# A change to a kernel

A Trainium2 kernel in Tile. Each change is traced through the code before it is run; then its result is given, and at the end why.

## The inputs

From the reference program:

~~~python
D_MODEL = 1024
BATCH = 1
SEQ = 1024
DEPTH = 1
DEC_BATCH = 1
DEC_SEQ = 64
PAST_LEN = 512
CHUNK = 64
QBLK = 128
D_MIX = D_MODEL
N_MIXERS = 4
G_WIDTH = D_MIX // N_MIXERS
HEAD_DIM = 64
N_HEADS = G_WIDTH // HEAD_DIM
CONV_W = 31
N_MEM = 256
MEM_HEADS = 4
MEM_HEAD_DIM = D_MODEL // MEM_HEADS
D_FF = 4 * D_MODEL
EPS = 1e-6
NEG_BIG = -1e30
SPLIT_SIZES = (G_WIDTH, G_WIDTH, G_WIDTH, G_WIDTH, G_WIDTH, N_HEADS, G_WIDTH, G_WIDTH, G_WIDTH, G_WIDTH, G_WIDTH, G_WIDTH, G_WIDTH)
P_IN = 12 * G_WIDTH + N_HEADS
kernel_name = 'hybrid_streaming_encoder_step'
_first_inputs = setup_inputs
_narrow_inputs = setup_inputs
~~~

The reference program's inputs, by name, type and shape:

~~~text
x_prompt: float32 [1, 1024, 1024]
x_sample: float32 [1, 64, 1024]
mem_prompt: float32 [1, 256, 1024]
cache_conv: float32 [1, 1, 30, 256]
cache_fox_k: float32 [1, 1, 512, 4, 64]
cache_fox_v: float32 [1, 1, 512, 4, 64]
cache_fox_logf: float32 [1, 1, 512, 4]
state_hgrn: float32 [1, 1, 4, 64, 64]
cache_sb_k: float32 [1, 1, 512, 4, 64]
cache_sb_v: float32 [1, 1, 512, 4, 64]
cache_mem_k: float32 [1, 1, 256, 4, 256]
cache_mem_v: float32 [1, 1, 256, 4, 256]
norm_mix: float32 [1, 1024]
w_in: float32 [1, 1024, 3076]
b_fox_f: float32 [1, 4]
conv_w: float32 [1, 31, 256]
conv_b: float32 [1, 256]
conv_ln_g: float32 [1, 256]
conv_ln_b: float32 [1, 256]
hgrn_lb: float32 [1, 256]
hgrn_norm: float32 [1, 64]
w_out: float32 [1, 1024, 1024]
norm_mem: float32 [1, 1024]
w_mq: float32 [1, 1024, 1024]
w_mk: float32 [1, 1024, 1024]
w_mv: float32 [1, 1024, 1024]
w_mo: float32 [1, 1024, 1024]
norm_ffn: float32 [1, 1024]
w_up: float32 [1, 1024, 4096]
w_down: float32 [1, 4096, 1024]
norm_final: float32 [1024]
~~~

## The kernel

This version passes the check below. Parts that the changes do not touch are left out, as marked.

~~~python
from contextlib import ExitStack
import concourse.bass as bass
import concourse.tile as tile
from concourse import mybir
from concourse._compat import with_exitstack
from concourse.masks import make_identity
F32 = mybir.dt.float32
F32R = mybir.dt.float32r
BF16 = mybir.dt.bfloat16
U8 = mybir.dt.uint8
AF = mybir.ActivationFunctionType
ALU = mybir.AluOpType
PSUM = bass.MemoryType.PSUM
DRAM = bass.MemoryType.DRAM
P = 128
D = 1024
KD = D // P
SP = 1024
SS = 64
T = SP + SS
# ... lines 21 to 23 left out
HD = 64
# ... lines 25 to 33 left out
PROJ_ORDER = "sb0 h0 sb1 ff cv fox0 h1 fox1 kv".split()
# ... lines 35 to 39 left out
def kernel_body(ctx: ExitStack, tc: tile.TileContext, *args):
    nc = tc.nc
    (x_prompt, x_sample, mem_prompt, cache_conv, cache_fox_k, cache_fox_v, cache_fox_logf,
     state_hgrn, cache_sb_k, cache_sb_v, cache_mem_k, cache_mem_v,
     norm_mix, w_in, b_fox_f, conv_w, conv_b, conv_ln_g, conv_ln_b, hgrn_lb, hgrn_norm,
     w_out, norm_mem, w_mq, w_mk, w_mv, w_mo, norm_ffn, w_up, w_down, norm_final) = args[:31]
# ... lines 46 to 49 left out
    w_in, w_out, w_mq, w_mk, w_mv, w_mo = w_in[0], w_out[0], w_mq[0], w_mk[0], w_mv[0], w_mo[0]
    w_up, w_down = w_up[0], w_down[0]
# ... lines 52 to 55 left out
    def act(out, in_, func, **kw):
        nc.scalar.activation(out=out, in_=in_, func=func, **kw)
    V, Q = nc.vector, nc.gpsimd
    nc.scalar.preload_act_table_set("natural_log_exp_and_others")
    const = ctx.enter_context(tc.tile_pool(name="const", bufs=1))
# ... lines 61 to 63 left out
    V.tensor_copy(out=ident_bf, in_=ident)
# ... lines 65 to 70 left out
    def causal(name, strict):
        m = const.tile([P, P], BF16, name=name)
        Q.memset(m, 0.0)
        Q.affine_select(out=m, in_=m, compare_op=ALU.is_ge, fill=NEG, base=-1 if strict else 0,
                        pattern=[[-1, P]], channel_multiplier=1)
        m2 = const.tile([P, SS], BF16, name=name + "2")
        Q.memset(m2, 0.0)
        for o in (0, 64):
            Q.affine_select(out=m2[o:o + 64], in_=m2[o:o + 64], compare_op=ALU.is_ge, fill=NEG,
# ... lines 80 to 85 left out
    for m in LEVELS[1:]:
        nb = 64 // m
        f = const.tile([P, nb], F32, name=f"lf{m}", tag="lvlf", bufs=1)
        Q.memset(f, 1.0)
        Q.affine_select(out=f, in_=f, compare_op=ALU.is_ge, fill=0.0, base=0,
                        pattern=[[-2 * m, nb]], channel_multiplier=1)
        Q.affine_select(out=f, in_=f, compare_op=ALU.is_ge, fill=0.0, base=m - 1,
                        pattern=[[2 * m, nb]], channel_multiplier=-1)
        u = const.tile([P, nb], U8, name=f"lu{m}")
        Q.tensor_copy(out=u, in_=f)
        lvl[m] = u
    def gain(src, name, queue=Q):
        t = const.tile([P, KD], F32, name=name)
        queue.dma_start(out=t, in_=src.rearrange("(k p) -> p k", p=P))
        return t
    g_mix = gain(norm_mix[0], "g_mix", nc.sync)
    g_mem = gain(norm_mem[0], "g_mem")
    g_ffn = gain(norm_ffn[0], "g_ffn")
    cvec = const.tile([P, 3, 2], F32, name="cvec")
    for j, v in enumerate((conv_b, conv_ln_g, conv_ln_b)):
        Q.dma_start(out=cvec[:, j, :], in_=v[0].rearrange("(k p) -> p k", p=P))
    hnorm = const.tile([P, 1], F32, name="hnorm")
    for o in (0, 64):
# ... lines 109 to 119 stand in the diff
        V.tensor_tensor(out=t, in0=y, in1=y, op=ALU.mult)
        V.scalar_tensor_tensor(out=t, in0=t, scalar=-0.5, in1=v, op0=ALU.mult, op1=ALU.mult)
        V.scalar_tensor_tensor(out=y, in0=t, scalar=1.5, in1=y, op0=ALU.add, op1=ALU.mult)
        return y
    def softplus_tail(out, z):
        act(out, z, AF.Abs)
        act(out, out, AF.Exp, scale=-1.0)
        act(out, out, AF.Ln, bias=1.0)
    def sigmoid(out, z):
        softplus_tail(out, z)
        V.scalar_tensor_tensor(out=out, in0=z, scalar=0.0, in1=out, op0=ALU.min, op1=ALU.subtract)
        act(out, out, AF.Exp)
    def split(hi, lo, src):
        act(hi, src, AF.Copy)
        V.tensor_tensor(out=lo, in0=src, in1=hi.bitcast(F32), op=ALU.subtract)
    wp = ctx.enter_context(tc.tile_pool(name="wp", bufs=2))
    early = {}
    def fetch_w(src, r0, kt, c0, cols=P):
        raw = wp.tile([P, KD, P], F32, name="wr", tag="wr")[:, :kt, :cols]
        nc.sync.dma_start(out=raw, in_=src[r0:r0 + kt * P, c0:c0 + cols].rearrange("(k p) c -> p k c", p=P))
        return raw
    def load_w(src, r0, kt, c0, dst=None):
        raw = early.pop(c0) if src is w_in and c0 in early else fetch_w(src, r0, kt, c0)
        hi, lo = dst or (wp.tile([P, KD, P], F32R, name=nm, tag=nm) for nm in ("wh", "wl"))
        split(hi[:, :kt], lo[:, :kt], raw)
        return hi, lo
    def mm3(ps, w, a, kt=KD, group=0):
        prio = tc.cur_priority
        for k in range(kt):
# ... lines 149 to 153 left out
            mm(ps, w[1][:, k], ah, False, k == kt - 1)
            if group and k % group == group - 1:
                tc.cur_priority = prio
    dram = ctx.enter_context(tc.tile_pool(name="dram", bufs=1, space=DRAM))
    xT_d = dram.tile([P, KD, T], F32, name="xT_d")
    pj_d = dram.tile([12, P, T], F32, name="pj_d")
    mkT_d = dram.tile([KD, P, NMEM], F32, name="mkT_d")
    mix_d = dram.tile([KD, P, T], F32, name="mix_d")
    x2_d = dram.tile([KD, P, T], F32, name="x2_d")
    hid_d = dram.tile([DFF // (2 * P), 7, P, 576], F32, name="hid_d")
    TT = [(i * P, P) for i in range(SP // P)] + [(SP, SS)]
    CH = [(0, 512), (512, 256), (768, 320)]
    GR = ((0, 512, [(0, 512)]), (512, 576, [(0, 320), (320, 256)]))
    pools = [ctx.enter_context(tc.tile_pool(name="ap", bufs=16))]
    mx = ExitStack()
    hx_ = mx.enter_context(tc.tile_pool(name="hx", bufs=16))
    def pair(which):
        return [pools[which].tile([P, 576], F32R, name="ap", tag="ap") for _ in range(2)]
    def pair0():
        return [hx_.tile([P, 512], F32R, name="hx", tag="hx") for _ in range(2)]
    hx = [[pair0() for _ in range(KD)], [pair(0) for _ in range(KD)]]
    def h_at(k, t0, n):
        g = 0 if t0 < 512 else 1
        t0 -= GR[g][0]
        return hx[g][k][0][:, t0:t0 + n], hx[g][k][1][:, t0:t0 + n]
    ps_mm = mx.enter_context(tc.tile_pool(name="ps_mm", bufs=2, space=PSUM))
    att = mx.enter_context(tc.tile_pool(name="att", bufs=2))
    wk = mx.enter_context(tc.tile_pool(name="wk", bufs=2))
    rb = wk.tile([P, T], F32, name="rb", tag="rb", bufs=1)
    with ExitStack() as pa:
        xa = pa.enter_context(tc.tile_pool(name="xa", bufs=1))
        ps_a = pa.enter_context(tc.tile_pool(name="ps_a", bufs=4, space=PSUM))
        ss = xa.tile([P, 9], F32, name="ss")
        V.memset(ss, 0.0)
        junk = att.tile([P, 2, D], BF16, name="junk", tag="vn")
        xt = []
        for i, (t0, n) in enumerate(TT):
            xt.append((att.tile([P, T], F32, name=f"xt{i}", tag=("vn", "qT")[i - 7])[:, :D] if i >= 7 else
                       xa.tile([P, D], F32, name=f"xt{i}")))
            nc.sync.dma_start(out=xt[i][:n], in_=x_prompt[t0:t0 + n] if i < 8 else x_sample)
            if i in (3, 6):
                c = (C_SK, C_SV)[i // 3 - 1]
                early[c] = fetch_w(w_in, 0, KD, c)
        def stats(c0, cn, tiles):
            for i in tiles:
                n = TT[i][1]
                if i % 2:
                    V.tensor_tensor_reduce(out=junk[:n, 1], in0=xt[i][:n], in1=xt[i][:n], scale=1.0, scalar=0.0,
                                           op0=ALU.mult, op1=ALU.add, accum_out=ss[:n, i:i + 1])
                else:
                    act(junk[:n, 0], xt[i][:n], AF.Square, accum_out=ss[:n, i:i + 1])
            r = rstd_chain(xa, len(tiles), ss[:, tiles[0]:tiles[0] + len(tiles)], "ra", scale=1.0 / D)
            pr = ps_a.tile([P, 512], F32, name="pr", tag="pr", bufs=1)
            for j, i in enumerate(tiles):
                n = TT[i][1]
                dg = xa.tile([P, P], F32, name="dg", tag="dg", bufs=2)
                V.tensor_scalar(out=dg[:n, :n], in0=ident[:n, :n], scalar1=r[:n, j:j + 1], scalar2=None, op0=ALU.mult)
                mm(pr[:, j * P:j * P + n], ones[:n], dg[:n, :n], True, True)
            act(rb[:, c0:c0 + cn], pr[:, :cn], AF.Copy)
        for c0, cn in CH:
            tiles = [i for i, (t0, n) in enumerate(TT) if c0 <= t0 < c0 + cn]
            for k in range(KD):
                px = ps_a.tile([P, 512], F32, name="px", tag="px")
                for i in tiles:
                    t0, n = TT[i]
                    nc.tensor.transpose(px[:, t0 - c0:t0 - c0 + n], xt[i][:n, k * P:(k + 1) * P], ident[:n, :n])
                hi, lo = h_at(k, c0, cn)
                act(hi, px[:, :cn], AF.Identity, scale=g_mix[:, k:k + 1])
                V.scalar_tensor_tensor(out=lo, in0=px[:, :cn], scalar=g_mix[:, k:k + 1], in1=hi.bitcast(F32),
                                       op0=ALU.mult, op1=ALU.subtract)
                xs = xa.tile([P, 512], F32, name="xs", tag="xs", bufs=4)
                if k % 2:
                    V.tensor_copy(out=xs[:, :cn], in_=px[:, :cn])
                else:
                    act(xs[:, :cn], px[:, :cn], AF.Copy)
                nc.sync.dma_start(out=xT_d[:, k, c0:c0 + cn], in_=xs[:, :cn])
            stats(c0, cn, tiles)
    ps_zl = mx.enter_context(tc.tile_pool(name="ps_zl", bufs=1, space=PSUM))
    ps_zs = mx.enter_context(tc.tile_pool(name="ps_zs", bufs=1, space=PSUM))
    ps_tr = mx.enter_context(tc.tile_pool(name="ps_tr", bufs=1, space=PSUM))
    ps_hg = mx.enter_context(tc.tile_pool(name="ps_hg", bufs=1, space=PSUM))
    ps_cv = mx.enter_context(tc.tile_pool(name="ps_cv", bufs=1, space=PSUM))
    hc = mx.enter_context(tc.tile_pool(name="hc", bufs=1))
# ... lines 237 to 248 left out
    def project(c0, sink, src=w_in, moving=h_at, chunks=CH):
        together([(c0, sink)], src, moving, chunks)
    def products(work):
        ps = ps_mm.tile([P, 512], F32, name="pm", tag="mm")
# ... lines 253 to 261 left out
    def together(parts, src=w_in, moving=h_at, chunks=CH):
        ws = [load_w(src, 0, KD, c0) for c0, _ in parts]
        for j, (t0, n) in enumerate(chunks):
            for w, (_, sink) in zip(ws, parts):
                ps = products(lambda ps: mm3(ps[:, :n], w, lambda k: moving(k, t0, n), group=4))
                hand_over(sink(ps[:, :n], j))
    def project_narrow(c0, cols, sink):
        w = fetch_w(w_in, 0, KD, c0, cols)
        for j, (t0, n) in enumerate(CH):
            def work(ps):
                for part in range(2):
                    for k in range(KD):
                        c = 32 * (k % 4)
                        mm(ps[c:c + cols, :n], w[:, k], h_at(k, t0, n)[part].bitcast(F32), part == 0 and k < 4,
# ... lines 276 to 278 left out
    def natural(src, j, out_p, out_s, cs, keep=None):
        t0, n = CH[j]
        i0, nf = t0 // P, n // P
        ps = ps_mm.tile([P, 4, P], F32, name="pn", tag="mm")
# ... lines 283 to 320 left out
        for src, out in ((w_mk, mk_p), (w_mv, mv_p)):
# ... lines 322 to 333 left out
    held = []
    tiles = {}
# ... lines 336 to 363 left out
        tiles[kind, hp] = qT, kT, vn
# ... lines 365 to 370 left out
    def halves(t):
        return t[:, :PAST], t[:, PAST:]
# ... lines 373 to 378 left out
        ps = ps_tr.tile([P, 4, P], F32, name="pc", tag="tr")
# ... lines 380 to 388 left out
        V.scalar_tensor_tensor(out=v, in0=z1, scalar=0.0, in1=v, op0=ALU.min, op1=ALU.subtract)
        V.tensor_tensor_scan(out=v[:, ::-1], data0=z[:, n - 1:0:-1], data1=v[:, ::-1], initial=-NEG,
                             op0=ALU.add, op1=ALU.subtract)
        act(v, v, AF.Exp, scale=-1.0)
# ... lines 393 to 395 left out
        V.tensor_reduce(out=mxv[:, 0:1], in_=z, axis=mybir.AxisListType.X, op=ALU.max, negate=True)
        p = score_buf("fp")[:, :n]
        act(p, z, AF.Exp, bias=mxv[:, 0:1], accum_out=mxv[:, 1:2])
        V.reciprocal(out=mxv[:, 1:2], in_=mxv[:, 1:2])
        act(p, p, AF.Copy, scale=mxv[:, 1:2])
# ... lines 401 to 468 left out
        for cols, kk in ((slice(0, PAST), kc), (slice(PAST, n), [t[:, SP:T] for t in k])):
# ... lines 470 to 503 left out
        V.tensor_tensor_scan(out=c[:, :n], data0=src, data1=src, initial=prev[0] if prev[0] is not None else 0.0,
                             op0=ALU.add, op1=ALU.bypass)
        prev[0] = wk.tile([4, 1], F32, name="ckl", tag="ckl")
        V.tensor_copy(out=prev[0], in_=c[:, n - 1:n])
        for c0 in range(0, n, 256):
# ... lines 509 to 521 left out
        ps = ps_cv.tile([P, 4, P], F32, name="plc", tag="cv")
# ... lines 523 to 525 left out
        V.tensor_copy(out=lf.rearrange("p (a b) -> p a b", a=4), in_=ps[:4])
        ck_sum(lf, PAST, SP)
    def sink_f(ps, j):
        t0, n = CH[j]
        fz = wk.tile([4, 512], F32, name="fz", tag="nat")[:, :n]
# ... lines 531 to 534 left out
        V.tensor_tensor(out=fz, in0=fz, in1=rb[0:4, t0:t0 + n], op=ALU.mult)
        act(fz, fz, AF.Identity, bias=bff)
        softplus_tail(fl, fz)
        V.scalar_tensor_tensor(out=fl, in0=fz, scalar=0.0, in1=fl, op0=ALU.min, op1=ALU.subtract)
# ... lines 539 to 596 left out
    HW = CW - 1
    CN = 288
# ... lines 599 to 605 left out
    ps = ps_cv.tile([P, 4, 64], F32, name="pcw", tag="cv")
# ... lines 607 to 609 left out
    V.tensor_copy(out=cwT, in_=ps[:, 0:2, :CW])
    hT = const.tile([P, 2, HW], F32, name="hT")
    V.tensor_copy(out=hT, in_=ps[:, 2:4, :HW])
    def lane_conv():
        tails = [None, None]
        for t0, n in [(t, min(CN, SP - t)) for t in range(0, SP, CN)] + [(SP, SS)]:
# ... lines 616 to 655 left out
            sq = [ct_(f"sq{ct}", f"ce{ct}", CN + HW)[:, :n] for ct in range(2)]
# ... lines 657 to 675 left out
        return hc.tile([P, CX], F32, name=name, tag=tag or name, **({"bufs": bufs} if bufs else {}))
# ... lines 677 to 682 left out
    def lane_hgrn():
        state = {}
        step = 0
        for hp, (t0, n) in [(hp, c) for hp in range(2) for c in ((0, 384), (384, 384), (768, 320))]:
# ... lines 687 to 701 left out
            act(kk, z, AF.Exp, scale=-1.0)
            b = ht("hb")[:, :n]
# ... lines 704 to 706 left out
            def nat(src, name):
                d = hc.tile([P, 3, P], F32, name=name, tag=name)
                ps = ps_hg.tile([P, 3, P], F32, name="ph" + name, tag="hg")
                for g, (g0, gn) in enumerate(groups):
                    nc.tensor.transpose(ps[:gn, g], src[:, g0:g0 + gn], ident)
                evac(d[:, :nf], ps[:, :nf])
                if tail:
                    Q.memset(d[SS:, nf], 0.0)
# ... lines 715 to 718 left out
            def level(m):
# ... lines 720 to 729 left out
                act(xv[:, :, :m], xv[:, :, :m], AF.Exp, scale=-1.0)
                V.tensor_tensor(out=q0[0:64, :, m:], in0=xv[0:64, :, m:], in1=qv[0:64, :, m:], op=ALU.mult)
                Q.tensor_tensor(out=q1[64:128, :, m:], in0=xv[64:128, :, m:], in1=qv[64:128, :, m:], op=ALU.mult)
                Q.tensor_tensor(out=ykv[:, :, :m], in0=xv[:, :, :m], in1=kv[:, :, :m], op=ALU.mult)
                return m, yk, yq
            _, yk, yq = level(64)
# ... lines 736 to 740 left out
            for two in ((32, 16), (8, 4), (2, 1)):
                pz = ps_hg.tile([P, 2, 3, 2, 32], F32, name="pz", tag="hg")
                ready = []
                for m in two:
                    ready.append(level(m))
# ... lines 746 to 751 left out
                for li, (m, yk, yq) in enumerate(ready):
                    nb = 32 // m
                    for par in range(2):
                        r = slice(64 * par, 64 * par + 64)
# ... lines 756 to 763 left out
            V.tensor_tensor(out=dq, in0=q, in1=kk, op=ALU.mult)
# ... lines 765 to 767 left out
            V.tensor_tensor(out=tv, in0=vT, in1=pd[:, :n], op=ALU.mult)
            ke = ht("hke", "hd")[:, :n]
            for g0, gn in groups:
                act(ke[:, g0:g0 + gn], b[:, g0:g0 + gn], AF.Exp, scale=-1.0, bias=b[:, g0 + gn - 1:g0 + gn])
            Q.tensor_tensor(out=ke, in0=ke, in1=kk, op=ALU.mult)
# ... lines 773 to 776 left out
            Q.tensor_tensor(out=qe, in0=q, in1=eb, op=ALU.mult)
            yield 3
            o = ht("ho", "hq")[:, :n]
            for gi, (g0, gn) in enumerate(groups):
# ... lines 781 to 786 left out
                for h2 in range(2):
                    sl = slice(64 * h2, 64 * h2 + 64)
                    mm(po[sl, :gn], vn[:, gi, sl], sc[:, s_at + gi, h2, :gn], True, s0 is None)
                    if s0 is not None:
# ... lines 791 to 793 left out
                for h2 in range(2):
                    sl = slice(64 * h2, 64 * h2 + 64)
                    mm(pst[sl], kn[:, gi, sl], vn[:, gi, sl], True, True)
                s1 = hc.tile([P, HD], F32, name=f"s1{hp}", tag=f"st{hp}", bufs=2)
                if s0 is None:
                    V.tensor_copy(out=s1, in_=pst)
                else:
                    V.scalar_tensor_tensor(out=s1, in0=s0, scalar=eb[:, g0 + gn - 1:g0 + gn], in1=pst,
                                           op0=ALU.mult, op1=ALU.add)
                if gn == P:
                    state[hp] = s1
                if gn == SS or t0 + g0 + gn == SP:
                    dst = hg_s if gn == SS else hg_p
                    nc.sync.dma_start(out=dst[0, 0, 2 * hp:2 * hp + 2].rearrange("h k v -> (h k) v"), in_=s1)
            yield 3
            sq = ht("hsq", "hd")[:, :n]
            act(sq, o, AF.Square)
            pm = ps_hg.tile([P, 512], F32, name="phm", tag="hg")
            mm(pm[:, :n], ones_b, sq, True, True)
            gT = ht("hg", "hv")[:, :n]
            nc.sync.dma_start(out=gT, in_=pj_d[10 + hp][:, t0:t0 + n])
            r = rstd_chain(hc, n, pm[:, :n], ("hd", ("hx", 2), "hz"), scale=1.0 / HD)
            V.tensor_tensor(out=o, in0=o, in1=r, op=ALU.mult)
            sg = ht("hsg", "hlf")[:, :n]
            sigmoid(sg, gT)
            V.tensor_tensor(out=sg, in0=sg, in1=gT, op=ALU.mult)
            V.scalar_tensor_tensor(out=o, in0=o, scalar=hnorm, in1=sg, op0=ALU.mult, op1=ALU.mult)
            nc.sync.dma_start(out=mix_d[4 + hp][:, t0:t0 + n], in_=o)
            yield 4
    class Lane:
        def __init__(self, steps, rate, prio):
            self.steps, self.rate, self.prio, self.t, self.need = steps, rate, prio, 0.0, None
        def ready(self):
            return self.need is None or self.need in done
# ... lines 828 to 845 left out
            ln.t += y * ln.rate
    tc.cur_priority = PR_END
    def split_mix(k, src, t0, n, which):
        nc.sync.dma_start(out=src, in_=mix_d[k][:, t0:t0 + n])
        pr = pair(which)
        split(pr[0][:, :n], pr[1][:, :n], src)
        return pr
    n = GR[0][1]
    stage = [att.tile([P, 2 * n], F32, name="mix", tag=tag, bufs=b) for tag, b in (("qT", 2), ("kT", 1), ("vn", 2))]
    stage = [t[:, i * n:(i + 1) * n] for t in stage for i in range(2)]
# ... lines 856 to 887 stand in the diff
        V.scalar_tensor_tensor(out=hf[:, :cn], in0=xT[g][k][:, c0:c0 + cn], scalar=gains[:, k:k + 1],
                               in1=rr[:, c0:c0 + cn], op0=ALU.mult, op1=ALU.mult)
        return hf
    def rms_apply(g, gains, rr, which):
        dst = [pair(which) for _ in range(KD)]
        for c0, cn in GR[g][2]:
            for k in range(KD):
# ... lines 895 to 903 stand in the diff
            for c0, cn in GR[g][2]:
                ps = psum.tile([P, 512], F32, name="pa", tag="mm")
                mm3(ps[:, :cn], w, lambda k: (a[k][0][:, c0:c0 + cn], a[k][1][:, c0:c0 + cn]), kt)
                xs = xT[g][m][:, c0:c0 + cn]
# ... lines 908 to 915 stand in the diff
        ps4 = pm_.enter_context(tc.tile_pool(name="ps4", bufs=2, space=PSUM))
        def mem_kv(h, sample):
            kr = mw.tile([P, 2, G], F32, name="kr", tag="kr")
            vr = mw.tile([P, 2, G], F32, name="vr", tag="vr")
            vsrc = cache_mem_v if sample else mv_p
            nc.sync.dma_start(out=vr, in_=vsrc[0, 0, :, h, :].rearrange("(i p) d -> p i d", p=P))
            if sample:
                nc.sync.dma_start(out=kr, in_=cache_mem_k[0, 0, :, h, :].rearrange("(i p) d -> p i d", p=P))
                ps = ps3.tile([P, 2, 2, P], F32, name="pkt", tag="tr")
# ... lines 925 to 933 left out
            split(kh, kl, kT)
            vh = mw.tile([P, 2, G], F32R, name="vh", tag="vh", bufs=2)
            vl = mw.tile([P, 2, G], F32R, name="vl", tag="vl", bufs=2)
            split(vh, vl, vr)
            return kh, kl, vh, vl
        def mem_block(qp, op, kv, c0, n):
            kh, kl, vh, vl = kv
            pT = [mw.tile([P, 2, 512], F32R, name=f"pT{s}", tag=f"pT{s}") for s in range(2)]
            for i in range(0, n, P):
                w = min(P, n - i)
                ts = slice(c0 + i, c0 + i + w)
# ... lines 945 to 952 left out
                V.tensor_scalar(out=sv[:w, 0:1], in0=sv[:w, 0:1], scalar1=-1.0, scalar2=None, op0=ALU.mult)
                p = mw.tile([P, G], F32, name="mp", tag="mp", bufs=2)
                act(p[:w], ps[:w], AF.Exp, bias=sv[:w, 0:1], accum_out=sv[:w, 1:2])
                V.reciprocal(out=sv[:w, 1:2], in_=sv[:w, 1:2])
                V.tensor_scalar(out=p[:w], in0=p[:w], scalar1=sv[:w, 1:2], scalar2=None, op0=ALU.mult)
# ... lines 958 to 960 left out
                split(pT[0][:, :, i:i + w], pT[1][:, :, i:i + w], pt[:, :, :w])
            for d in range(2):
                po = ps4.tile([P, 512], F32, name="pmo", tag="po")
                ds_ = slice(d * P, (d + 1) * P)
# ... lines 965 to 968 left out
                split(op[d][0][:, c0:c0 + n], op[d][1][:, c0:c0 + n], po[:, :n])
        LATER = 10 ** 5
        def load_x(g, k):
            t0, n, _ = GR[g]
            nc.sync.dma_start(out=xT[g][k], in_=xT_d[:, k, t0:t0 + n])
        def mem_q(g, h, h2):
            qp = [pair2(), pair2()]
            for d in range(2):
                w = load_w(w_mq, 0, KD, (2 * h + d) * P)
                for c0, cn in GR[g][2]:
                    ps = ps1.tile([P, 512], F32, name="pq", tag="mm")
                    tc.cur_priority += LATER
                    mm3(ps[:, :cn], w, lambda k: (h2[k][0][:, c0:c0 + cn], h2[k][1][:, c0:c0 + cn]), group=4)
                    tc.cur_priority -= LATER
                    qf = mw.tile([P, 512], F32, name="qf", tag="qf")
                    act(qf[:, :cn], ps[:, :cn], AF.Copy, scale=1.0 / 16.0)
                    split(qp[d][0][:, c0:c0 + cn], qp[d][1][:, c0:c0 + cn], qf[:, :cn])
# ... lines 986 to 992 left out
        def ahead(m):
            load_x(0, m)
            if m == 1:
                t0, n, _ = GR[1]
                mix.append([split_mix(k, wide()[:, :n], t0, n, 1) for k in range(KD)])
        dense_add(0, w_out, 0, KD, mix[0], ps1, ahead)
        h2 = rms_apply(0, g_mem, rms_stats(0, ps2, "sc"), 0)
        dense_add(1, w_out, 0, KD, mix[1], ps1, lambda m: load_x(1, m))
        for g in range(2):
            rr = rms_stats(1 - g, ps2, "sc")
            qp, om = {0: mem_q(g, 0, h2)}, []
            for h in range(H):
                if h < H - 1:
                    qp[h + 1] = mem_q(g, h + 1, h2)
                om += mem_att(g, h, qp.pop(h))
# ... lines 1008 to 1024 stand in the diff
        return psm.tile([P, 2, 512], F32, name="pz", tag="z", bufs=3)
    def halves(t):
        return t.rearrange("p (j n) -> p j n", j=2)
    def mul(ps, w, b, start, cols):
        for k, (bh, bl) in enumerate(b):
            last = k == len(b) - 1
            mm(ps, w[0][:, k], bh[:, cols], start and k == 0, False, skip_group_check=not start)
            mm(ps, w[0][:, k], bl[:, cols], False, False, skip_group_check=not start)
            mm(ps, w[1][:, k], bh[:, cols], False, last, skip_group_check=not start)
    def mul2(ps, w, b, start, n=N2):
        mul(ps[:, 0, :HN], w, b, start, slice(0, HN))
        mul(ps[:, 1, :n - HN], w, b, start, slice(HN, n))
    def split_pool(hi, lo, src):
# ... lines 1038 to 1069 stand in the diff
        return pr
    def sums(a11, a12, a21, a22, s1, eng):
        eng.tensor_tensor(out=s1, in0=a21, in1=a22, op=ALU.add)
# ... lines 1073 to 1094 stand in the diff
        plus(halves(c12), halves(t1), Z[:, :, :HN])
# ... lines 1096 to 1117 stand in the diff
        Q.tensor_tensor(out=t4[:, :N1], in0=c21[:, :N1], in1=t2[:, :N1], op=ALU.subtract)
        for f, t in ((B11, c11), (T1, c12), (B21, c21), (T2, t2), (B22, c22), (T3, t3), (T4, t4)):
            nc.sync.dma_start(out=hid_d[i, f, :, :WIDTH[f]], in_=t[:, :WIDTH[f]])
    fz_ctx.close()
    wq = ctx.enter_context(tc.tile_pool(name="wq", bufs=2))
    fq = ctx.enter_context(tc.tile_pool(name="fq", bufs=6))
    fs = ctx.enter_context(tc.tile_pool(name="fs", bufs=2))
    NJ = KD // 2
    xT = [[unit("xt")[:, :n] for k in range(KD)] for g, (t0, n, _) in enumerate(GR)]
    for j in range(NJ):
        for k in (2 * j, 2 * j + 1):
            for g, (t0, n, _) in enumerate(GR):
                nc.sync.dma_start(out=xT[g][k], in_=x2_d[k][:, t0:t0 + n])
    a1 = [unit("xt")[:, :N1] for j in range(NJ)]
    places = ([lambda: pools[0].tile([P, 576], F32R, name="ap", tag="ap")] * 16
              + [lambda: fq.tile([P, 576], F32R, name="fq", tag="fq")] * 6
              + [lambda: unit("ap", F32R)] * 14 + [lambda: unit("aq", F32R)] * 8)
    turn = [0]
    def place():
        turn[0] += 1
# ... lines 1138 to 1144 stand in the diff
                raw = unit("aq")[:, :n]
                nc.sync.dma_start(out=raw, in_=hid_d[i, f, :, :n])
                pr = [place()[:, :n] for _ in range(2)]
# ... lines 1148 to 1169 stand in the diff
            t = GR[g][0] + c0 + i
            np_ = max(0, min(w, SP - t))
            ss = fs.tile([P, 2], F32, name="fss", tag="fss")
            ps = banks()
            yt = [unit("aq") for _ in range(2)]
            for kb in range(2):
                for k in range(4):
                    nc.tensor.transpose(ps[:w, kb, k * P:(k + 1) * P], xT[g][4 * kb + k][:, c0 + i:c0 + i + w], ident)
                act(yt[kb][:w, :512], ps[:w, kb], AF.Square, accum_out=ss[:w, kb:kb + 1])
            V.tensor_tensor(out=ss[:w, 0:1], in0=ss[:w, 0:1], in1=ss[:w, 1:2], op=ALU.add)
            r = rstd_chain(fs, 1, ss[:w, 0:1], "rf", scale=1.0 / D, parts=w)
            for kb in range(2):
                V.scalar_tensor_tensor(out=yt[kb][:w, :512], in0=ps[:w, kb], scalar=r, in1=gf[kb][:w, :512],
                                       op0=ALU.mult, op1=ALU.mult)
                ys = slice(kb * 512, (kb + 1) * 512)
                if np_:
                    nc.sync.dma_start(out=y_p[t:t + np_, ys], in_=yt[kb][:np_, :512])
                if np_ < w:
                    nc.sync.dma_start(out=y_s[t + np_ - SP:t + w - SP, ys], in_=yt[kb][np_:w, :512])
# ... lines 1189 to 1195 stand in the diff
                nc.sync.dma_start(out=gf[i][:, :512], in_=norm_final[i * 512:(i + 1) * 512].partition_broadcast(P))
# ... lines 1197 to 1210 stand in the diff
                tmp = unit("aq")[:, :N1]
                act(tmp, W, AF.Copy)
# ... lines 1213 to 1231 stand in the diff
            if end:
                plus(x21, x21, a1[j])
# ... lines 1234 to 1255 stand in the diff
        'state_hgrn', 'cache_sb_k', 'cache_sb_v', 'cache_mem_k', 'cache_mem_v',
        'norm_mix', 'w_in', 'b_fox_f', 'conv_w', 'conv_b', 'conv_ln_g', 'conv_ln_b', 'hgrn_lb', 'hgrn_norm',
        'w_out', 'norm_mem', 'w_mq', 'w_mk', 'w_mv', 'w_mo', 'norm_ffn', 'w_up', 'w_down', 'norm_final']
_KV = (1, 1, SP, H, HD)
_KVS = (1, 1, SS, H, HD)
_OUTS = [(1, SP, D), (1, SS, D), (1, 1, CW - 1, G), _KV, _KV, (1, 1, SP, H), (1, 1, H, HD, HD), _KV, _KV,
         (1, 1, NMEM, 4, 256), (1, 1, NMEM, 4, 256),
         (1, 1, CW - 1, G), _KVS, _KVS, (1, 1, SS, H), (1, 1, H, HD, HD), _KVS, _KVS]
def kernel(**inputs):
    import numpy as _np
# ... lines 1266 to 1271 left out
    for name in _INS:
        a = _np.ascontiguousarray(inputs[name])
        arrays[f"in_{name}_dram"] = a
        args.append(nc.dram_tensor(f"in_{name}_dram", a.shape, _mybir.dt.from_np(a.dtype), kind="ExternalInput").ap())
    for i, shape in enumerate(_OUTS):
        args.append(nc.dram_tensor(f"out_{i}_dram", shape, _mybir.dt.float32, kind="ExternalOutput").ap())
# ... lines 1278 to 1281 left out
~~~

## The check

Each version is built for the chip and then run in the instruction-level simulator with its race detector on. The run must end, and the outputs must be finite and agree with the reference within bounds. A version can fail by a data race, a semaphore race, a deadlock, NaN or inf, wrong values, a read of memory that it has not written, or a refusal by the build. The simulator fills memory that was never written with NaN and refuses most reads of bytes that still belong to an earlier tile. Tile gives a tile its slot at its first write; tiles of one tag take their slots in the order in which the code first writes them, while other ready work may be reordered; a deadlock over slots is found when the kernel is built.

## Change 1, to the kernel above

~~~diff
--- before.py
+++ after.py
@@ -109,11 +109,14 @@
         Q.dma_start(out=hnorm[o:o + 64], in_=hgrn_norm[0].rearrange("(p o) -> p o", o=1))
     bff = const.tile([4, 1], F32, name="bff")
     Q.dma_start(out=bff, in_=b_fox_f[0].rearrange("(p o) -> p o", o=1))
-    def rstd_chain(pool, n, mean_sq, tag, scale=1.0, parts=P, out=None):
+    def rstd_chain(pool, n, mean_sq, tag, scale=1.0, parts=P, out=None, tiles=None):
         tags = [tag + c for c in "vyt"] if isinstance(tag, str) else tag
         tags = [dict(tag=g) if isinstance(g, str) else dict(zip(("tag", "bufs"), g)) for g in tags]
-        v, y, t = (out if c == "y" and out is not None else pool.tile([P, n], F32, name="rs" + c, **g)[:parts]
-                   for c, g in zip("vyt", tags))
+        if tiles:
+            v, y, t = tiles[0][:, :n], out, tiles[1][:, :n]
+        else:
+            v, y, t = (out if c == "y" and out is not None else pool.tile([P, n], F32, name="rs" + c, **g)[:parts]
+                       for c, g in zip("vyt", tags))
         V.tensor_scalar(out=v, in0=mean_sq, scalar1=scale, scalar2=EPS, op0=ALU.mult, op1=ALU.add)
         act(y, v, AF.Ln)
         act(y, y, AF.Exp, scale=-0.5)
@@ -856,32 +859,33 @@
     stage += [wk.tile([P, n], F32, name="mix", tag="st") for _ in range(2)]
     mix = [[split_mix(k, stage[k], 0, n, 0) for k in range(KD)]]
     mx.close()
-    UB = {"ap": 16, "aq": 12, "xt": 20}
-    up_ = ctx.enter_context(tc.tile_pool(name="up", bufs=16))
-    pools.append(up_)
+    units = {tag: ctx.enter_context(tc.tile_pool(name=tag + "2", bufs=n))
+             for tag, n in (("ap", 16), ("xt", 20), ("aq", 12))}
+    pools.append(units["ap"])
     def unit(tag, dt=F32):
-        return up_.tile([P, 576], dt, name=tag, tag=tag, bufs=UB[tag])
+        return units[tag].tile([P, 576], dt, name=tag, tag=tag)
     xT = [[unit("xt")[:, :n] for k in range(KD)] for g, (t0, n, _) in enumerate(GR)]
     def pair2():
         return [unit("aq", F32R) for _ in range(2)]
     def wide():
         return unit("aq")
-    def sumsq(g):
+    def sumsq(g, tiles):
         n = GR[g][1]
-        s2 = wide()
-        for k in range(KD):
-            sq = s2 if k == 0 else wide()
+        s2 = tiles[0] if tiles else wide()
+        for k in (0, 4, 1, 5, 2, 6, 3, 7):
+            sq = s2 if k == 0 else tiles[1] if tiles else wide()
             act(sq[:, :n], xT[g][k], AF.Square)
             if k:
                 V.tensor_tensor(out=s2[:, :n], in0=s2[:, :n], in1=sq[:, :n], op=ALU.add)
         return s2
-    def rms_stats(g, psum, tag):
-        s2 = sumsq(g)
+    def rms_stats(g, psum, tag, tiles=None):
+        s2 = sumsq(g, tiles)
         rr = unit("xt")
         for c0, cn in GR[g][2]:
             ps = psum.tile([P, 512], F32, name="pr", tag=tag)
             mm(ps[:, :cn], ones, s2[:, c0:c0 + cn], True, True)
-            rstd_chain(up_, cn, ps[:, :cn], [("xt", UB["xt"])] * 3, scale=1.0 / D, out=rr[:, c0:c0 + cn])
+            rstd_chain(units["xt"], cn, ps[:, :cn], "xxx", scale=1.0 / D, out=rr[:, c0:c0 + cn],
+                       tiles=tiles or (unit("xt"), unit("xt")))
         return rr
     def normed(g, k, gains, rr, c0, cn):
         hf = unit("xt")
@@ -895,9 +899,9 @@
                 hf = normed(g, k, gains, rr, c0, cn)
                 split(dst[k][0][:, c0:c0 + cn], dst[k][1][:, c0:c0 + cn], hf[:, :cn])
         return dst
-    def dense_add(g, src, r0, kt, a, psum, ahead=None, store=False):
+    def dense_add(g, src, r0, kt, a, psum, ahead=None, store=False, after=None):
         t0, n, _ = GR[g]
-        for m in range(KD):
+        for m in (0, 4, 1, 5, 2, 6, 3, 7) if after else range(KD):
             w = load_w(src, r0, kt, m * P)
             if ahead:
                 ahead(m)
@@ -908,8 +912,11 @@
                 V.tensor_tensor(out=xs, in0=xs, in1=ps[:, :cn], op=ALU.add)
             if store:
                 nc.sync.dma_start(out=x2_d[m][:, t0:t0 + n], in_=xT[g][m])
+            if after:
+                after(m)
+    pm1 = ExitStack()
+    ps1 = pm1.enter_context(tc.tile_pool(name="ps1", bufs=3, space=PSUM))
     with ExitStack() as pm_:
-        ps1 = pm_.enter_context(tc.tile_pool(name="ps1", bufs=3, space=PSUM))
         mw = pm_.enter_context(tc.tile_pool(name="mw", bufs=1))
         ps2 = pm_.enter_context(tc.tile_pool(name="ps2", bufs=2, space=PSUM))
         ps3 = pm_.enter_context(tc.tile_pool(name="ps3", bufs=1, space=PSUM))
@@ -1008,17 +1015,16 @@
             HALF = KD // 2
             dense_add(g, w_mo, 0, HALF, om[:HALF], ps1)
             if g == 0:
-                h2 = rms_apply(1, g_mem, rr, 0)
+                rm1, h2 = rr, rms_apply(1, g_mem, rr, 0)
+                dense_add(g, w_mo, HALF * P, KD - HALF, om[HALF:], ps1, store=True)
             else:
                 rr0, h3 = rr, rms_apply(0, g_ffn, rr, 0)
-            dense_add(g, w_mo, HALF * P, KD - HALF, om[HALF:], ps1, store=True)
     N1, N2, HN = 512, 576, 288
     NU = DFF // (2 * P)
     B11, T1, B21, T2, B22, T3, T4 = range(7)
     WIDTH = {B11: N1, B21: N1, T4: N1, T1: N2, T2: N2, B22: N2, T3: N2}
     fz_ctx = ExitStack()
     fz = fz_ctx.enter_context(tc.tile_pool(name="fz", bufs=12))
-    psm = ctx.enter_context(tc.tile_pool(name="psm", bufs=2, space=PSUM))
     def bank():
         return psm.tile([P, 512], F32, name="pw", tag="w", bufs=2)
     def banks():
@@ -1038,32 +1044,44 @@
         act(hi, src, AF.Copy)
         Q.tensor_tensor(out=lo, in0=src, in1=hi.bitcast(F32), op=ALU.subtract)
     t1s = [fz.tile([P, N2], F32, name=f"t1_{i}", bufs=1) for i in range(2)]
-    for t in t1s:
-        Q.memset(t[:, N1:], 0.0)
-    rr1 = rms_stats(1, psm, "w")
-    late = [lambda: fz.tile([P, N2], F32R, name="fz", tag="fz")] * 12
-    late = [lambda: unit("aq", F32R)] * 12 + late
+    late = [lambda: unit("aq", F32R)] * 12 + [lambda: fz.tile([P, N2], F32R, name="fz", tag="fz")] * 12
     hb = {B11: h3[:4], B21: h3[4:]}
     for f in (T2, T1, B22):
         hb[f] = [[late.pop(0)() for _ in range(2)] for k in range(4)]
     for f in (T3, T4):
         hb[f] = [[unit("xt", F32R) for _ in range(2)] for k in range(4)]
-    for k in range(4):
-        h12 = normed(1, k, g_ffn, rr1, 0, N2)
-        h11 = normed(0, k, g_ffn, rr0, 0, N1)
+    def scaled(g, k, rr):
+        n = GR[g][1]
+        hf = unit("ap")
+        V.scalar_tensor_tensor(out=hf[:, :n], in0=xT[g][k], scalar=g_ffn[:, k:k + 1], in1=rr[:, :n],
+                               op0=ALU.mult, op1=ALU.mult)
+        return hf
+    def forms(m):
+        if m < 4:
+            return
+        k = m - 4
+        h11, h21 = scaled(0, k, rr0), scaled(0, k + 4, rr0)
+        h12 = scaled(1, k, rm1)
         V.tensor_tensor(out=h11[:, :N1], in0=h12[:, :N1], in1=h11[:, :N1], op=ALU.subtract)
         act(h11[:, N1:], h12[:, N1:], AF.Copy)
-        h22 = normed(1, k + 4, g_ffn, rr1, 0, N2)
-        t2 = unit("xt")
+        h22 = scaled(1, k + 4, rm1)
+        t2 = unit("ap")
         V.tensor_tensor(out=t2, in0=h22, in1=h11, op=ALU.subtract)
         split(*hb[T2][k], t2)
         split(*hb[T1][k], h11)
         split(*hb[B22][k], h22)
         Q.tensor_tensor(out=h12, in0=h22, in1=h12, op=ALU.subtract)
         split_pool(*hb[T3][k], h12)
-        h21 = normed(0, k + 4, g_ffn, rr0, 0, N1)
         Q.tensor_tensor(out=h21[:, :N1], in0=h21[:, :N1], in1=t2[:, :N1], op=ALU.subtract)
         split_pool(hb[T4][k][0][:, :N1], hb[T4][k][1][:, :N1], h21[:, :N1])
+    dense_add(1, w_mo, HALF * P, KD - HALF, om[HALF:], ps1, store=True, after=forms)
+    pm1.close()
+    psm = ctx.enter_context(tc.tile_pool(name="psm", bufs=2, space=PSUM))
+    q = rms_stats(1, psm, "w", t1s)
+    V.reciprocal(out=rm1[:, :N2], in_=rm1[:, :N2])
+    V.tensor_tensor(out=q, in0=q, in1=rm1, op=ALU.mult)
+    for t in t1s:
+        Q.memset(t[:, N1:], 0.0)
     def wform(src):
         pr = [unit("ap", F32R)[:, :4 * P].rearrange("p (k c) -> p k c", k=4) for _ in range(2)]
         split(*pr, src)
@@ -1073,22 +1091,29 @@
         eng.tensor_tensor(out=a21, in0=a11, in1=a21, op=ALU.subtract)
         eng.tensor_tensor(out=a11, in0=s1, in1=a11, op=ALU.subtract)
         eng.tensor_tensor(out=a12, in0=a12, in1=a11, op=ALU.subtract)
-    def square(c):
-        act(c, c, AF.Relu)
-        act(c, c, AF.Square)
+    def square(out, c, scale=None):
+        if scale is None:
+            act(out, c, AF.Relu)
+        else:
+            V.scalar_tensor_tensor(out=out, in0=c, scalar=0.0, in1=scale, op0=ALU.max, op1=ALU.mult)
+        act(out, out, AF.Square)
     def plus(out, a, b, eng=V):
         eng.tensor_tensor(out=out, in0=a, in1=b, op=ALU.add)
     for i in range(NU):
         r1 = fetch_w(w_up, 0, KD, 2 * i * P)
         r2 = fetch_w(w_up, 0, KD, (2 * i + 1) * P)
-        wh, wl = (wp.tile([P, KD, P], F32R, name=nm, tag=nm) for nm in ("wh", "wl"))
-        split(wh, wl, r1)
-        s1 = unit("ap")[:, :4 * P].rearrange("p (k c) -> p k c", k=4)
+        pa, pb = ([wp.tile([P, KD, P], F32R, name=nm, tag=nm) for nm in ("wh", "wl")] for _ in range(2))
+        split(*pa, r1)
+        s1 = fz.tile([P, 4, P], F32, name="s1", tag="s1", bufs=1)
         sums(r1[:, :4], r1[:, 4:], r2[:, :4], r2[:, 4:], s1, V)
-        S2, S1, S4, S3, A22 = (wform(r) for r in (r1[:, :4], s1, r1[:, 4:], r2[:, :4], r2[:, 4:]))
+        S2, S1 = wform(r1[:, :4]), wform(s1)
+        S3 = wform(r2[:, :4])
+        S4, A22 = [t[:, :4] for t in pb], [t[:, 4:] for t in pb]
+        split(*S4, r1[:, 4:])
+        split(*A22, r2[:, 4:])
         t1 = t1s[i % 2]
         W, Z, X = bank(), banks(), banks()
-        mul(W, (wh[:, :4], wl[:, :4]), hb[B11], True, slice(0, N1))
+        mul(W, [t[:, :4] for t in pa], hb[B11], True, slice(0, N1))
         act(t1[:, :N1], W, AF.Copy)
         mul2(Z, S2, hb[T2], True)
         c12 = unit("ap")
@@ -1096,22 +1121,21 @@
         mul2(X, S1, hb[T1], True)
         c22 = unit("ap")
         plus(halves(c22), halves(t1), X[:, :, :HN])
-        mul(W, (wh[:, 4:], wl[:, 4:]), hb[B21], False, slice(0, N1))
+        mul(W, [t[:, 4:] for t in pa], hb[B21], False, slice(0, N1))
         c11 = unit("ap")
-        act(c11[:, :N1], W, AF.Relu)
-        act(c11[:, :N1], c11[:, :N1], AF.Square)
+        square(c11[:, :N1], W)
+        mul2(Z, S3, hb[T3], False)
+        plus(halves(c22), halves(c22), Z[:, :, :HN])
+        square(c22, c22, q)
         mul2(X, S4, hb[B22], False)
         plus(halves(c12), halves(c12), X[:, :, :HN])
-        square(c12)
-        mul2(Z, S3, hb[T3], False)
-        plus(halves(c22), halves(c22), Z[:, :, :HN])
-        square(c22)
+        square(c12, c12, q)
         mul2(Z, A22, hb[T4], False, N1)
         c21 = unit("ap")
         plus(c21[:, :HN], t1[:, :HN], Z[:, 0, :HN])
         plus(c21[:, HN:N1], t1[:, HN:N1], Z[:, 1, :N1 - HN])
-        square(c21[:, :N1])
-        t3, t2, t4 = (unit("xt") for _ in range(3))
+        square(c21[:, :N1], c21[:, :N1])
+        t3, t2, t4 = unit("xt"), unit("xt"), unit("ap")
         Q.tensor_tensor(out=t3, in0=c22, in1=c12, op=ALU.subtract)
         Q.tensor_tensor(out=c12[:, :N1], in0=c12[:, :N1], in1=c11[:, :N1], op=ALU.subtract)
         Q.tensor_tensor(out=t2, in0=c22, in1=c12, op=ALU.subtract)
@@ -1138,7 +1162,7 @@
         return places[(turn[0] - 1) % len(places)]()
     def hidden(c):
         hb = {}
-        for f in (B11, T1, B21, T2, B22, T3, T4):
+        for f in (B11, T2, T1, B21, T3, B22, T4):
             hb[f] = []
             n = WIDTH[f]
             for i in (2 * c, 2 * c + 1):
@@ -1148,22 +1172,7 @@
                 (split_pool if f in (T3, T4) else split)(*pr, raw)
                 hb[f].append(pr)
         return hb
-    def down_w(c, j):
-        raw = wp.tile([P, KD, P], F32, name="wr", tag="wr").rearrange("p (k m) c -> p k m c", m=2)
-        nc.sync.dma_start(out=raw.rearrange("p k m c -> p k (m c)"),
-                          in_=w_down[4 * c * P:4 * (c + 1) * P, 2 * j * P:2 * (j + 1) * P].rearrange(
-                              "(k p) c -> p k c", p=P))
-        raw = raw.rearrange("p (k h) m c -> p h m k c", h=2)
-        return [raw[:, h, m] for m in range(2) for h in range(2)]
     gf = []
-    count = [0]
-    def wpair():
-        count[0] += 1
-        return [(wp, wq)[count[0] % 2].tile([P, KD, P], F32R, name=nm, tag=nm) for nm in ("wh", "wl")]
-    def form(dst, slot, src, n=2):
-        pr = [t[:, slot:slot + n] for t in dst]
-        split(*pr, src)
-        return pr
     def finish(g, c0, n):
         for i in range(0, n, P):
             w = min(P, n - i)
@@ -1189,7 +1198,7 @@
     NC = DFF // (4 * P)
     for c in range(NC):
         hb = hidden(c)
-        end = c == NC - 1
+        end, rest = c == NC - 1, []
         if end:
             for i in range(2):
                 gf.append(unit("ap"))
@@ -1197,14 +1206,25 @@
         for j in range(NJ):
             x11, x21 = xT[0][2 * j], xT[0][2 * j + 1]
             x12, x22 = xT[1][2 * j], xT[1][2 * j + 1]
-            a11, a12, a21, a22 = down_w(c, j)
-            p1, p2 = wpair(), wpair()
-            A11, A12 = form(p1, 0, a11), form(p1, 2, a12)
+            raw = wp.tile([P, KD, P], F32, name="wr", tag="wr")
+            nc.sync.dma_start(out=raw.rearrange("p (k m) c -> p k (m c)", m=2),
+                              in_=w_down[4 * c * P:4 * (c + 1) * P, 2 * j * P:2 * (j + 1) * P].rearrange(
+                                  "(k p) c -> p k c", p=P))
+            pa = [wp.tile([P, KD, P], F32R, name=nm, tag=nm) for nm in ("wh", "wl")]
+            pb = [wq.tile([P, KD, P], F32R, name=nm, tag=nm) for nm in ("wh", "wl")]
+            split(*(t[:, :4] for t in pa), raw[:, 0::2])
             s1 = fs.tile([P, 2, P], F32, name="s1", tag="s1")
-            sums(a11, a12, a21, a22, s1, Q)
-            if not end:
-                S1, S4 = form(p1, 4, s1), form(p2, 4, a12)
-            S2, S3, A22 = form(p2, 0, a11), form(p2, 2, a21), form(p2, 6, a22)
+            sums(raw[:, 0::4], raw[:, 2::4], raw[:, 1::4], raw[:, 3::4], s1, Q)
+            if end:
+                p = [place()[:, :4 * P].rearrange("p (k c) -> p k c", k=4) for _ in range(2)]
+                split(*(t[:, :2] for t in p), s1)
+                split(*(t[:, 2:] for t in p), raw[:, 2::4])
+                rest.append([[t[:, i:i + 2] for t in p] for i in (0, 2)])
+            else:
+                split(*(t[:, 4:6] for t in pa), s1)
+            split(*pb, raw)
+            A11, A12, S1 = ([t[:, i] for t in pa] for i in (slice(0, 4, 2), slice(1, 4, 2), slice(4, 6)))
+            S2, S4, S3, A22 = ([t[:, i::4] for t in pb] for i in (0, 2, 1, 3))
             W, Z = bank(), banks()
             mul(W, A11, hb[B11], True, slice(0, N1))
             if c:
@@ -1213,19 +1233,19 @@
                 plus(a1[j], a1[j], tmp, Q)
             else:
                 act(a1[j], W, AF.Copy)
+            mul2(Z, S2, hb[T2], True)
+            plus(halves(x12), halves(x12), Z[:, :, :HN])
             if not end:
                 X = banks()
                 mul2(X, S1, hb[T1], True)
                 plus(halves(x22), halves(x22), X[:, :, :HN])
             mul(W, A12, hb[B21], False, slice(0, N1))
             plus(x11, x11, W)
-            mul2(Z, S2, hb[T2], True)
-            plus(halves(x12), halves(x12), Z[:, :, :HN])
+            mul2(Z, S3, hb[T3], False)
+            plus(halves(x22), halves(x22), Z[:, :, :HN])
             if not end:
                 mul2(X, S4, hb[B22], False)
                 plus(halves(x12), halves(x12), X[:, :, :HN])
-            mul2(Z, S3, hb[T3], False)
-            plus(halves(x22), halves(x22), Z[:, :, :HN])
             mul2(Z, A22, hb[T4], False, N1)
             plus(x21[:, :HN], x21[:, :HN], Z[:, 0, :HN])
             plus(x21[:, HN:], x21[:, HN:], Z[:, 1, :N1 - HN])
@@ -1234,22 +1254,15 @@
                 plus(x12[:, :N1], x12[:, :N1], a1[j], Q)
                 plus(x22[:, :N1], x22[:, :N1], a1[j], Q)
         if end:
-            ws = []
-            for j in range(NJ):
-                a11, a12, a21, a22 = down_w(c, j)
-                p = wpair()
-                s1 = fs.tile([P, 2, P], F32, name="s1", tag="s1")
-                sums(a11, a12, a21, a22, s1, Q)
-                ws.append((form(p, 0, s1), form(p, 2, a12)))
             finish(0, 0, N1)
             for c0, cn in GR[1][2]:
                 cols = slice(c0, c0 + cn)
                 for j in range(NJ):
                     x12, x22 = xT[1][2 * j][:, cols], xT[1][2 * j + 1][:, cols]
                     W = bank()[:, :cn]
-                    mul(W, ws[j][0], hb[T1], True, cols)
+                    mul(W, rest[j][0], hb[T1], True, cols)
                     plus(x22, x22, W)
-                    mul(W, ws[j][1], hb[B22], False, cols)
+                    mul(W, rest[j][1], hb[B22], False, cols)
                     plus(x12, x12, W)
                 finish(1, c0, cn)
 _INS = ['x_prompt', 'x_sample', 'mem_prompt', 'cache_conv', 'cache_fox_k', 'cache_fox_v', 'cache_fox_logf',
~~~

### Trace

**1. The hunks, in order.**
- `rstd_chain`: new `tiles` argument. With it, v and t are slices of given tiles and y is `out`.
- Pool `up` becomes three pools (`ap` 16, `xt` 20, `aq` 12). `sumsq` and `rms_stats` take `tiles`, and `sumsq` visits k as 0,4,1,5,2,6,3,7.
- `dense_add`: `after` callback and the same m order. `ps1` moves to `pm1`, which outlives `pm_`.
- The g == 1 second-half `dense_add` leaves the loop. `rm1` keeps group 1's memory-norm rstd.
- `forms` builds T1..T4 and B22 inside that `dense_add`; `psm` opens later; `q` = new rstd / `rm1`; t1s are borrowed as scratch.
- Up loop: `pb` from wp, `s1` from fz, `square` with a scale, Z's S3 before X's S4, `t4` on `ap`.
- `hidden` order; down weights re-sliced from `raw`; `rest` replaces `ws`.

**2. `rstd_chain` on t1s.** `rms_stats(1, psm, "w", t1s)` makes s2 = t1s[0], and v = `tiles[0][:, :n]` is that same tile. Does chunk 1 destroy sums that chunk 2 needs? Chunk 1 is (0,320): the matmul reads s2[:, 0:320], then v overwrites columns 0..319. Chunk 2 reads s2[:, 320:576], untouched. v then overwrites 0..255. t lands in t1s[1], whose squares have all been added. y goes to rr columns 0..319, then 320..575, so all of q is written. The memset of t[:, 512:] follows in code and Tile orders it after those accesses. Closed.

**3. Is the deferred scale algebraically right?** Group 1 operands become x·g·rm1, and group 0 keeps rr0. T1 and T2 mix columns of both groups, but the finished c12 and c22 depend only on group 1 columns and c11, c21 only on group 0. The true c12 is therefore c12·rr/rm1 = c12·q per column. `square(c12, c12, q)` does max(c,0)·q and then Square; q is positive. c11 and c21 take no scale. `V.reciprocal` on rm1 comes after all `scaled(1, ...)` reads in code. Correct.

**4. Winograd order, up.** c12 = t1 + Z(S2T2), and c22 = t1 + X(S1T1). Then Z += S3T3 and c22 += Z; X += S4B22 and c12 += X; Z += A22T4 and c21 = t1 + Z. c12 reads Z before S3 and c22 reads X before S4, both in code order. The sums match the old ones. Padding: t1[:, 512:] is zero, and h11[:, 512:] = h12 is B12 − 0. T4 is written and read only to 512 (`mul2(..., N1)`).

**5. The xt slots, 20.** In the loop at g = 1: 16 xT + rm1, then v, rr0, t make exactly 20. v and t release, leaving 18, and hf has two slots.
In `forms`, T3 and T4 take 4 xt tiles per k.
- k = 0 (m = 4): 2 free, plus xT[0][0] and xT[0][4] after `scaled(0, ...)`. That gives 4, enough.
- k = 1: xT[0][1] and xT[0][5] give 2; two are missing. Is this a deadlock? xT[1][0] and xT[1][4] are finished by m = 0, 4 but are still read by the later `sumsq(1)`. That read needs only t1s (own tags, bufs=1) and visits 0,4 first: `act(sq[:, :n], xT[g][k], AF.Square)`. It writes no xt tile and needs no PSUM, so it is ready work that may move ahead of the blocked split. Its two releases complete the four.
- k = 2 uses xT[0][2], xT[0][6] and xT[1][1], xT[1][5]; k = 3 uses xT[0][3], xT[0][7] and xT[1][2], xT[1][6].

Each needed square depends on `dense_add` trips already complete. q's first write comes after all T3/T4 tiles, when rr0 and the last xT[1] tiles are releasable: 16 + rm1 + q fit. In the up loop 16 + q + t3 + t2 = 19. With t1s as the squares' scratch this chain is acyclic.

**6. Other tags in `forms`.** aq: T2 takes 8 and T1 takes 4 (k = 0, 1), so 12. fz: T1's other 4 plus B22's 8, so 12. `sumsq(1)` no longer takes aq. ap: h11, h21, h12, h22, t2 are five per k. Where `om` lives is in left-out lines; in the 16 ap slots the second half holds 8 and leaves 8, enough. If `om` came from mw the move past `pm_` would matter, but the printed lines do not show that.

t1s and fz reuse mw's space after its last reader. Those readers depend on nothing in `forms`.

**7. PSUM.** Inside `pm_` ps1 still holds 3 of the banks, as before. ps2..ps4 close, then `pm1.close()`, then psm opens with w 2 + z 3×2 = 8 banks, the eight the Trainium skill gives per partition. `psm` in `bank` is looked up at call time, after its assignment. The pools nest properly within PSUM.

**8. Space.** Units: 48 × 2304 bytes in all, unchanged. fz grows by `s1`, 2048, to 12·2304 + 2·2304 + 2048 = 34304. With ap 36864, wp 24576 and units 110592 this is 206336 plus const. The Trainium skill puts usable space near 208 KiB, leaving about 6,500 for const. The printed const tiles are small; left-out lines hide the rest. The printed parts of mw (kr, vr, vh, vl, pT, mp, qf and kh, kl) come to a comparable size in the same place and already fit. Not closed exactly, but no overflow is shown.

**9. Up weights.** `pa` and `pb` take both wh and both wl slots; the next trip waits for release, with no cycle. `pa` is split from r1 before `sums` changes it. S4 = r1[:, 4:] and A22 = r2[:, 4:] are read after. ap per trip: 6 + c12, c22, c11, c21, t4 = 11 of 16.

**10. Down weights.** The old view gives index 4kk + 2h + m: a11 = 0::4, a12 = 2::4, a21 = 1::4, a22 = 3::4, as `sums` now passes. `raw[:, 0::2]` is 0,2,4,6 = a11, a12, a11, a12, so A11 = slice(0,4,2) and A12 = slice(1,4,2). After `sums`, pb slices (0, 2, 1, 3) are S2, S4, S3, A22. In the last chunk pa[:, 4:6] is unwritten, but S1 is read only under `if not end`.

**11. `place`.** Each chunk uses 28 of 44. At c = 7 turns are 196..223, then 224..231 for `rest`; these reuse turns 180..187, all of c = 6 (168..195), released once c = 6 ends. hb[T1] and hb[B22] of c = 7 stay untouched. gf takes the two ap slots outside the 14. `rest[j]` holds S1 in [:, 0:2] and S4 in [:, 2:4], and x22, x12 receive P5 and P5+P3 as before.

**12. Operand legality.** Pool's new work (memset, subtractions) is all in SBUF; PSUM is read by ScalarE and VectorE only. `scaled` and `square` use SBUF tiles starting at partition 0.

**13. Weighing.** No printed line yields a wrong value, an unwritten read or an unordered access. The riskiest new access is the T3/T4 write at k = 1, waiting on xT[1] tiles that a later-coded reader holds; t1s as that reader's scratch closes it. A slot deadlock ranks first among residual risks and SBUF space second. The forecast is a pass.

Verdict before the run: it passes the check (chance of passing: 80 in 100).

### Result

The version passed the check. It also gave the right result on a Trainium2 chip.

## Why change 1 passed

A near version deadlocked:

~~~text
DeadlockException: Deadlock detected!
Tile xt_11720 (needed by I-12004, InstTensorTensor from kernel.py::1045) is waiting for a slot of tag 'xt' (without tag= or offset=, a tile's tag is its name) of pool 'xt2' (bufs=20); all of that tag's slots are held by xt_11707, xt_11708, xt_11709, xt_11710, xt_11711, xt_11712, xt_11715, xt_11716, xt_11717, xt_11718, xt_11719, xt_8035, xt_8036, xt_8037, xt_8038, xt_8039, xt_8040, xt_8041, xt_8042, xt_8947.
[cut]
~~~

From that version to this one:

~~~diff
--- before.py
+++ after.py
@@ -870,9 +870,9 @@
     def wide():
         return unit("aq")
-    def sumsq(g):
+    def sumsq(g, tiles):
         n = GR[g][1]
-        s2 = wide()
-        for k in range(KD):
-            sq = s2 if k == 0 else wide()
+        s2 = tiles[0] if tiles else wide()
+        for k in (0, 4, 1, 5, 2, 6, 3, 7):
+            sq = s2 if k == 0 else tiles[1] if tiles else wide()
             act(sq[:, :n], xT[g][k], AF.Square)
             if k:
@@ -880,5 +880,5 @@
         return s2
     def rms_stats(g, psum, tag, tiles=None):
-        s2 = sumsq(g)
+        s2 = sumsq(g, tiles)
         rr = unit("xt")
         for c0, cn in GR[g][2]:
~~~

The riskiest place is `hb[f] = [[unit("xt", F32R) for _ in range(2)] for k in range(4)]` for T3 and T4: 16 `xt` tiles that live into the up loop, while `xT[1]` (8) and `rm1` (1) still hold slots of 20. The 8 `xT[1]` slots come free only after `sumsq` squares them.

In the near version `sumsq` took its scratch from `wide()`, an `aq` tile. By then `forms` writes T2's 8 tiles and T1's first 4 into `aq`, all 12 slots, released only in the up loop. That loop needs T3 and T4 first, so the wait is a cycle. The message fits: 20 holders, likely `xt_8035` to `xt_8042` as `xT[1]`, `xt_8947` as `rm1`, and eleven T3/T4 tiles. `xt_11720`, the twelfth, is likely T4's low half at k = 2, written by `split_pool`'s subtract.

This version passes `t1s` on to `sumsq`, so `s2 = tiles[0] if tiles else wide()` and the matching `sq` line need no `aq` slot. Each square can then run once its trip is done and free its `xT[1]` slot. The order `(0, 4, 1, 5, 2, 6, 3, 7)` matches the trips of `dense_add`; either edit alone was not run. The slot rule is the check's own text.

The trace in hindsight. Step 5 decided it: the squares need only `t1s`, so `xT[1]` can drain while T3 and T4 wait. It gave the true cause.
Step 5 is false in "k = 1: xT[0][1] and xT[0][5] give 2; two are missing", and step 13 repeats it as "the T3/T4 write at k = 1". The later `scaled(0, ...)` reads can run ahead. The near run placed eleven T3/T4 tiles (2 free + 8 `xT[0]` + `rr0`) and stopped at the twelfth, at k = 2. Step 5's lines for k = 2 and k = 3 are false with it: by that count only one tile of k = 2 and the four of k = 3 need `xT[1]` slots, and `rr0` is free before the last T3/T4 tiles. Step 12 is false in saying that `square` uses SBUF tiles: `square(c11[:, :N1], W)` reads the PSUM bank `W`, which is legal because ScalarE does the read.
Step 6 rested on left-out lines for where `om` lives, and step 8 left the SBUF total open because of unseen const and `mw` tiles. The pass settles that both work in the build.

To carry over. When a change writes long-lived tiles into a tag before the last reader of that tag's old tiles, check that this reader's own scratch comes from slots that the long-lived tiles do not fill, and that it can run trip by trip.
